# A change to a kernel

A Trainium2 kernel in Tile for eight cores. Each change is traced through the code before it is run; then its result is given, and at the end why.

## The inputs

From the reference program:

~~~python
D_MODEL = 4096
BATCH = 1
SEQ = 256
DEPTH = 1
CHUNK = 64
LEFT_CHUNKS = 8
BAND = LEFT_CHUNKS + 1
ATT_WIDTH = D_MODEL // 2
CONV_WIDTH = D_MODEL - ATT_WIDTH
N_HEADS = 16
HEAD_DIM = ATT_WIDTH // N_HEADS
MAX_REL = 256
CONV_K = 31
PLE_DIM = 256
EPS = 1e-6
NEG_INF = -1e30
IN_COLS = 4 * ATT_WIDTH + 3 * CONV_WIDTH
kernel_name = "hymba_chunked_attn_conformer_conv_block"
_drawn_inputs = setup_float32
def setup_float32(seed: int = 0) -> dict:
    key = jax.random.key(0)
    ks = jax.random.split(key, 20)
    n = jax.random.normal
    f = jnp.float32
    return {
        "x": n(ks[0], (BATCH, SEQ, D_MODEL), f),
        "p": n(ks[1], (DEPTH, BATCH, SEQ, PLE_DIM), f),
        "norm_in_g": 1.0 + 0.05 * n(ks[2], (DEPTH, D_MODEL), f),
        "w_in": n(ks[3], (DEPTH, D_MODEL, IN_COLS), f) * D_MODEL ** -0.5,
        "rel_table": 0.1 * n(ks[4], (DEPTH, N_HEADS, 2 * MAX_REL + 1), f),
        "w_dw": n(ks[5], (DEPTH, CONV_K, CONV_WIDTH), f) * CONV_K ** -0.5,
        "b_dw": 0.02 * n(ks[6], (DEPTH, CONV_WIDTH), f),
        "conv_ln_g": 1.0 + 0.05 * n(ks[7], (DEPTH, CONV_WIDTH), f),
        "conv_ln_b": 0.02 * n(ks[8], (DEPTH, CONV_WIDTH), f),
        "w_pw": n(ks[9], (DEPTH, CONV_WIDTH, CONV_WIDTH), f) * CONV_WIDTH ** -0.5,
        "b_pw": 0.02 * n(ks[10], (DEPTH, CONV_WIDTH), f),
        "attn_out_g": 1.0 + 0.05 * n(ks[11], (DEPTH, ATT_WIDTH), f),
        "conv_out_g": 1.0 + 0.05 * n(ks[12], (DEPTH, CONV_WIDTH), f),
        "w_out": n(ks[13], (DEPTH, D_MODEL, D_MODEL), f) * D_MODEL ** -0.5,
        "ple_norm_g": 1.0 + 0.05 * n(ks[14], (DEPTH, D_MODEL), f),
        "w_ple_gate": n(ks[15], (DEPTH, D_MODEL, D_MODEL), f) * D_MODEL ** -0.5,
        "b_ple_gate": 0.02 * n(ks[16], (DEPTH, D_MODEL), f),
        "w_ple": n(ks[17], (DEPTH, PLE_DIM, D_MODEL), f) * PLE_DIM ** -0.5,
        "final_g": 1.0 + 0.05 * n(ks[18], (D_MODEL,), f),
    }
def setup_float32(seed=0):
    import zlib
    import numpy as np
    out = dict(_drawn_inputs(seed))
    spreads = {}
    factors = {'b_dw': 3.814,
     'conv_ln_g': 2.827,
     'conv_ln_b': 8.0,
     'b_pw': 5.087,
     'attn_out_g': 3.434,
     'conv_out_g': 3.451,
     'ple_norm_g': 27.21,
     'b_ple_gate': 64.0}
    for name, (base, spread) in spreads.items():
        noise = np.random.default_rng([zlib.crc32(name.encode()), seed]).standard_normal(out[name].shape)
        drawn = base * np.exp(spread * noise) if base else spread * noise
        out[name] = __import__('jax').numpy.asarray(drawn.astype(out[name].dtype))
    for name, factor in factors.items():
        out[name] = (out[name] * factor).astype(out[name].dtype)
    return out
def setup_inputs():
    return {k: jnp.asarray(v).astype(jnp.bfloat16) for k, v in setup_float32(0).items()}
~~~

## The kernel

This version passes the check below. Parts that the changes do not touch are left out, as marked.

~~~python
import concourse.bass as bass
import concourse.tile as tile
from concourse import mybir
from concourse.kernels.custom_comms.operand import DstId, remote_transfer
from concourse.libnrt import PhysicalAddress, get_dma_mask_from_physical, logical_to_physical_core_id
from concourse.masks import make_identity
BF = mybir.dt.bfloat16
F32 = mybir.dt.float32
AF = mybir.ActivationFunctionType
ALU = mybir.AluOpType
AX = mybir.AxisListType
ENG = mybir.EngineType
CORES = ("core_a", "core_b", "hbm")
EPS = 1e-6
NEG = -1e30
def input_shard_spec():
    return {
        "rel_table": (None, CORES, None),
        "w_dw": (None, None, CORES),
        "b_dw": (None, CORES),
        "conv_ln_g": (None, CORES),
        "conv_ln_b": (None, CORES),
        "w_pw": (None, None, CORES),
        "b_pw": (None, CORES),
        "attn_out_g": (None, CORES),
        "conv_out_g": (None, CORES),
        "w_out": (None, None, CORES),
        "ple_norm_g": (None, CORES),
        "w_ple_gate": (None, None, CORES),
        "b_ple_gate": (None, CORES),
        "w_ple": (None, None, CORES),
        "final_g": (CORES,),
    }
def kernel(tc: tile.TileContext, ins: dict, outs: list) -> None:
    nc = tc.nc
    out = outs[0]
# ... lines 37 to 43 left out
def _body(tc, nc, ins, out, cp, wp, sb, pp):
    x = ins["x"][0]
    w_in = ins["w_in"][0]
    def ct(shape, dt, name):
        return cp.tile(shape, dt, name=name, tag=name)
    def wt(shape, dt, name, tag=None, bufs=1):
        return sb.tile(shape, dt, name=name, tag=tag or name, bufs=bufs)
    def acc(name):
        return pp.tile([128, 512], F32, name=name, tag="acc", bufs=5)
    def trp(shape, dt, name):
        return pp.tile(shape, dt, name=name, tag="tr", bufs=3)
    def wchunk(shape, name):
        return wp.tile(shape, BF, name=name, tag="w", bufs=19)
    st_all = ct([128, 8, 4], F32, "st_all")
    s_full = ct([128, 8, 514], BF, "s_all")
    s_all = s_full[:, :, 0:512]
    ya_full = ct([128, 8, 520], BF, "ya_all")
    ya_all = ya_full[:, :, 0:516]
    yc_full = ct([128, 8, 520], BF, "yc_all")
    yc_all = yc_full[:, :, 0:516]
    xo = ct([128, 12 * 256 + 4], BF, "xo")
    xr = ct([128, 12 * 256 + 4], BF, "xr")
    h1_all = ct([128, 8, 514], BF, "h1_all")
    h_all = [s_full, h1_all]
    o_all = [ya_full[:], yc_full[:]]
    with (
        tc.manual_schedule(engines={ENG.PE, ENG.SP, ENG.DVE, ENG.Activation, ENG.Pool}),
        tc.collective(
            replica_groups=[list(range(8))],
            shared_outs=[t[:] for t in (xr, st_all, s_full, ya_full, yc_full, h1_all)],
            sems=10,
        ) as cc,
    ):
        def exchange(i, dst, src):
            inc = cc.remote_dma_broadcast_einops(
                dst[:].bitcast(mybir.dt.uint16) if dst.dtype == BF else dst[:], src[:].bitcast(mybir.dt.uint16) if src.dtype == BF else src[:], remote_sem=cc.sems[i], repeat="R p f -> S p R f"
            )
            cc.wait_inc(cc.sems[i], inc, acquire=[dst[:]])
        vec0 = ct([20, 128], BF, "vec0")
        warm = ct([128, 512], BF, "warm")
        nc.vector.memset(warm[:], 0.0)
        wps = acc("warm_ps")
        def warm_up(n):
            for _ in range(n):
                nc.tensor.matmul(wps[:], lhsT=warm[:, 0:128], rhs=warm[:], start=True, stop=True)
        warm_up(5)
        ident = ct([128, 128], BF, "ident")
        make_identity(nc, ident[:])
        xs, wa = [], []
        def load_x(ci):
            xc = wt([128, 2, 512], BF, f"xs{ci}", "xs", 5)
            cols = slice(ci * 512, ci * 512 + 512) if ci < 2 else bass.ds(own0 + (ci - 2) * 512, 512)
            (nc.scalar if ci < 2 else nc.sync).dma_start(out=xc[:], in_=x[:, cols].rearrange("(t p) k -> p t k", p=128))
            if ci == 0:
                nc.scalar.dma_start(out=vec0[0:8, :], in_=ins["norm_in_g"][0, 0:1024].rearrange("(a b) -> a b", b=128))
            xs.append(xc)
        def rows_of(ci):
            return ci * 512 if ci < 2 else own0 + (ci - 2) * 512 if ci < 5 else oth0 + (ci - 5) * 512
        def w_rows(ci, n, col):
            r = rows_of(ci)
            return w_in[slice(r, r + n) if ci < 2 else bass.ds(r, n), bass.ds(pid * 256 + col, 256)].rearrange("(c p) n -> p c n", p=128)
        def gate_dma(dma, behind):
            if behind is not None:
                tc.add_manual_dep(dma.ins, behind.ins.name, mybir.DependencyInfo(mybir.DependencyClass.Sync, mybir.DependencyReason.DATA),
                                  reason="the exchange goes first")
        def load_wa(ci, behind=None):
            wc = wchunk([128, 4, 512], f"wa{ci}")
            for g in range(2):
                if ci == 0:
                    for c in (2 * g, 2 * g + 1):
                        rows = w_in[c * 128:(c + 1) * 128, bass.ds(pid * 256 + 8192, 256)]
                        rows = bass.AP(rows.tensor, rows.offset, [rows.ap[0], [2048, 2], [1, 256]])
                        nc.sync.dma_start(out=wc[:, c, :].rearrange("p (g n) -> p g n", n=256), in_=rows)
                    continue
                if ci != 5:
                    gate_dma(nc.sync.dma_start(out=wc[:, :, g * 256:(g + 1) * 256], in_=w_rows(ci, 512, 8192 + 2048 * g)), None if g else behind)
            wa.append(wc)
            if ci == 5:
                load_wa5(0)
        def load_wa5(half, behind=None):
            for g in range(2):
                rows = w_in[bass.ds(rows_of(5) + half * 256, 256), bass.ds(pid * 256 + 8192 + 2048 * g, 256)]
                gate_dma(nc.sync.dma_start(out=wa[5][:, 2 * half:2 * half + 2, g * 256:(g + 1) * 256], in_=rows.rearrange("(c p) n -> p c n", p=128)),
                         None if g else behind)
# ... lines 128 to 131 left out
        pid = nc.sync.partition_id()
# ... lines 133 to 135 left out
        for ci in range(5):
            if ci > 1:
                load_x(ci)
            if ci != 2:
                load_wa(ci if ci < 2 else ci - 1)
            if ci == 1:
                nc.sync.dma_start(out=vec0[8:20, :], in_=ins["norm_in_g"][0, bass.ds(own0, 1536)].rearrange("(a b) -> a b", b=128))
        load_wa(4)
        load_wa(5)
        omsg = [ct([128, 520], BF, f"omsg{t}") for t in range(2)]
        for m in omsg:
            nc.gpsimd.memset(m[:, 516:518].bitcast(F32), 0.0)
            nc.gpsimd.memset(m[:, 518:520].bitcast(F32), 4096 * EPS / 8)
        antid = ct([128, 128], BF, "antid")
        nc.gpsimd.memset(antid[:], 0.0)
        nc.gpsimd.affine_select(out=antid[:], in_=antid[:], compare_op=ALU.not_equal, fill=1.0,
                                base=-127, pattern=[[1, 128]], channel_multiplier=1)
        for t in (ya_full, yc_full):
            nc.gpsimd.memset(t[:, :, 516:520], 0.0)
        onesb = ct([128, 1], BF, "onesb")
        nc.vector.memset(onesb[:], 1.0)
        mhalf = ct([128, 2], F32, "mhalf")
        nc.vector.memset(mhalf[:], -0.5)
        vec1 = ct([78, 128], BF, "vec1")
        nc.gpsimd.dma_start(out=vec1[0:62, :], in_=ins["w_dw"][0].rearrange("k (j p) -> (k j) p", p=128))
        row = 62
        vrow = {}
        for nm in ("b_dw", "conv_ln_g", "conv_ln_b", "b_pw", "attn_out_g", "conv_out_g", "ple_norm_g"):
            n = ins[nm].shape[1] // 128
            nc.gpsimd.dma_start(out=vec1[row:row + n, :], in_=ins[nm][0].rearrange("(a b) -> a b", b=128))
            vrow[nm] = row
            row += n
        def load_in(name, base, behind=None, cs=range(4), tiles=None):
            tiles = [] if tiles is None else tiles
            for c in cs:
                t = wchunk([128, 8, 256], f"{name}{c}")
                for lo, ci in ((0, 4), (4, 5)) if c == 2 else ((0, 2 * c),):
                    n = 4 if c == 2 else 8
                    gate_dma(nc.sync.dma_start(out=t[:, lo:lo + n, :], in_=w_rows(ci, n * 128, base)), behind if c == cs[0] and lo == 0 else None)
                tiles.append(t)
            return lambda kt: tiles[kt // 8][:, kt % 8, :]
        def load_512(name, w, cs, behind=None):
            for c in cs:
                t = wchunk([128, 4, 512], f"{name}{c}")
                gate_dma(nc.sync.dma_start(out=t[:], in_=w[c * 512:(c + 1) * 512, :].rearrange("(c p) n -> p c n", p=128)), behind if c == cs[0] else None)
                big[name].append(t)
        def load_gate(side, cs, behind=None):
            for c in cs:
                if side == 0:
                    big["wg"].append(wchunk([128, 4, 512], f"wg{c}"))
                cols = slice(side * 256, side * 256 + 256)
                gate_dma(nc.sync.dma_start(out=big["wg"][c][:, :, cols], in_=ins["w_ple_gate"][0, c * 512:(c + 1) * 512, cols].rearrange("(c p) n -> p c n", p=128)),
                         behind if c == cs[0] else None)
        big = {"wo": [], "wg": []}
        wo = lambda kt: big["wo"][kt // 4][:, kt % 4, :]
        wg = lambda kt: big["wg"][kt // 4][:, kt % 4, :]
        xT = [ct([128, 256], BF, f"xT{k}") for k in range(8)]
        for part in (xo, xr):
# ... lines 194 to 196 left out
        gin = ct([128, 20], F32, "gin")
        def load_gin(lo, n):
            gin_ps = trp([128, 20], BF, f"gin_ps{lo}")
            nc.tensor.transpose(gin_ps[:, 0:lo + n], vec0[0:lo + n, :], ident[0:lo + n, 0:lo + n])
            nc.vector.tensor_copy(gin[:, lo:lo + n], gin_ps[:, lo:lo + n])
        def chip_of(arm):
            me = arm.logical % 8
            return me, [logical_to_physical_core_id(arm.logical - me + r, arm.node_id_4 & 1, trn_type="TRN2") for r in range(8)]
        def send_pair():
            u16 = mybir.dt.uint16
            for arm in tc.SwitchCoreId([ENG.Pool], n=256):
                me, chip = chip_of(arm)
                to = PhysicalAddress.from_phys(chip[me ^ 1])
                mask = get_dma_mask_from_physical(chip[me], chip[me ^ 1])
                assert mask == 0xffff
                cc.remote_dma_fused([remote_transfer(
                    dst_ids=[DstId(rid=to.rid, pnc=to.pnc)], dma_engine_mask=mask,
                    remote_sem=cc.sems[9].sem, src=xo[:].bitcast(u16), dst=xr[:].bitcast(u16))])
            cc.wait_inc(cc.sems[9], 16, acquire=[xr[:]])
        def xpose(kt):
            ci, q = kt // 4, kt % 4
            if kt in (0, 8):
                load_gin(kt, 12 if kt else 8)
            tp = trp([128, 256], BF, f"xtp{kt}") if kt < 3 or kt > 7 and kt % 4 < 3 else pp.tile([128, 256], BF, name=f"xtp{kt}", tag="acc", bufs=5)
            for t in range(2):
                nc.tensor.transpose(tp[:, t * 128:(t + 1) * 128], xs[ci][:, t, q * 128:(q + 1) * 128], ident[:])
            to = xT[kt][:] if kt < 8 else xT[kt]
            if kt in (1, 3, 5, 7, 9, 11, 13, 15):
                nc.scalar.activation(to, tp[:], AF.Copy, scale=gin[:, kt:kt + 1])
            else:
                nc.vector.tensor_scalar(out=to, in0=tp[:], scalar1=gin[:, kt:kt + 1], scalar2=None, op0=ALU.mult)
        def squares(ci):
            dst, at = (ssq, ci) if ci < 2 else (ssq_own, ci - 2)
            for t in range(2):
                jk = wt([128, 512], BF, f"sqj{ci}_{t}", "sqj", 2)
                if ci in (1, 3):
                    jk = wt([128, 512], BF, f"sqv{ci}_{t}", "sqv", 1)
                    nc.vector.tensor_tensor_reduce(out=jk[:], in0=xs[ci][:, t, :], in1=xs[ci][:, t, :], scale=1.0, scalar=0.0,
                                                   op0=ALU.mult, op1=ALU.add, accum_out=dst[:, t, at:at + 1])
                else:
                    nc.scalar.activation(jk[:], xs[ci][:, t, :], AF.Square, accum_out=dst[:, t, at:at + 1])
        def rsqrt_cols(name, ssum, n, width=2):
            ms = wt([128, width], F32, name + "_ms")
            nc.vector.tensor_scalar(out=ms[:], in0=ssum, scalar1=1.0 / n, scalar2=EPS, op0=ALU.mult, op1=ALU.add)
            r = wt([128, width], F32, name)
            nc.gpsimd.tensor_tensor(out=r[:], in0=ms[:], in1=mhalf[:, 0:width], op=ALU.pow)
            return r
        def bcast_prep(name, r, w):
            r2 = wt([128, 2, w], BF, name + "_2")
            nc.vector.tensor_copy(r2[:, 0, :], r[:])
            nc.vector.tensor_tensor(out=r2[:, 1, :], in0=r[:], in1=r2[:, 0, :], op=ALU.subtract)
            wide = wt([128, 2 * w, 128], BF, name + "_w")
            nc.vector.tensor_copy(wide[:], r2[:].rearrange("p a b -> p (a b)").unsqueeze(2).broadcast_to([128, 2 * w, 128]))
            return wide
        def bcast_rows(ps, wide, w):
            for i in range(w):
                for part in range(2):
                    nc.tensor.matmul(ps[:, i * 128:(i + 1) * 128], lhsT=wide[:, part * w + i, :], rhs=ident[:],
                                     start=(part == 0), stop=(part == 1))
        hank = [ct([128, 256], BF, f"hank{h}") for h in range(2)]
        p_sb = ct([128, 2, 256], BF, "p_sb")
        b_bc = ct([128, 512], BF, "b_bc")
        gf_bc = ct([128, 512], BF, "gf_bc")
        def load_small():
            for h in range(2):
                base = ins["rel_table"][0, h:h + 1, 129:385]
                ap = bass.AP(base.tensor, base.offset, [[1, 128], [1, 256]])
                nc.sync.dma_start(out=hank[h][:], in_=ap)
            nc.sync.dma_start(out=p_sb[:], in_=ins["p"][0, 0].rearrange("(t p) k -> p t k", p=128))
            nc.sync.dma_start(out=b_bc[:], in_=ins["b_ple_gate"][0:1, :].broadcast_to([128, 512]))
            nc.sync.dma_start(out=gf_bc[:], in_=ins["final_g"][:].unsqueeze(0).broadcast_to([128, 512]))
        w = {}
        XT = lambda k: xT[k][:] if k < 8 else xT[k]
        def break_loads():
            w["q"] = load_in("wq", 0)
            w["k"] = load_in("wk", 2048)
            w["v"] = load_in("wv", 4096)
            w["za"] = load_in("wza", 6144)
            load_small()
            w["zc0"] = wchunk([128, 8, 256], "wzc0")
            nc.sync.dma_start(out=w["zc0"][:, 0:4, :], in_=w_rows(0, 512, 12288))
        ag = []
        def ag_mm(k, half=None):
            for i in range(4) if half is None else (2 * half, 2 * half + 1):
                nc.tensor.matmul(ag[i][:, 0:256], lhsT=wa[k // 4][:, k % 4, i * 128:(i + 1) * 128], rhs=XT(k),
                                 start=(k == 0), stop=(k == 31))
        def ag_chunk(ci):
            for half in range(2):
                for kt in range(4 * ci, 4 * ci + 4):
                    ag_mm(kt, half)
        for kt in range(8):
# ... lines 288 to 291 left out
        for kt in range(4):
            ag_mm(kt)
        for kt in range(4, 8):
            ag_mm(kt, 0)
        for kt in range(4, 7):
            ag_mm(kt, 1)
        for kt in range(8, 16):
# ... lines 299 to 303 left out
        for kt in range(8, 12):
# ... lines 305 to 307 left out
        for kt in range(16, 20):
# ... lines 309 to 316 left out
        for ci in range(6, 8):
# ... lines 318 to 321 left out
        for kt in range(20, 32):
            if kt == 24:
                sx = wt([128, 2], F32, "sx")
                nc.vector.tensor_reduce(out=sx[:], in_=ssq[:], axis=AX.X, op=ALU.add)
                for part in (xo, xr):
                    nc.vector.tensor_tensor(out=sx[:], in0=sx[:], in1=part[:, 3072:3076].bitcast(F32), op=ALU.add)
                rx = rsqrt_cols("rx", sx[:], 4096)
                rows_x = bcast_prep("rbx", rx, 2)
            ag_mm(kt)
        wq, wk, wv, wza = w["q"], w["k"], w["v"], w["za"]
        vec_ps = trp([128, 78], BF, "vec_ps")
        nc.tensor.transpose(vec_ps[:], vec1[:], ident[0:78, 0:78])
        vec = ct([128, 78], F32, "vec")
        nc.vector.tensor_copy(vec[:], vec_ps[:])
        hv = ct([128, 4], F32, "hv")
        r0 = vrow["conv_ln_g"]
        nc.vector.tensor_scalar(out=hv[:], in0=vec[:, r0:r0 + 4], scalar1=0.5, scalar2=None, op0=ALU.mult)
        def vcol(nm, j):
            return vec[:, vrow[nm] + j:vrow[nm] + j + 1]
        def proj_T(name, w, j, ps=None, kts=range(32)):
            ps = ps or acc(name)
            for kt in kts:
                nc.tensor.matmul(ps[:, 0:256], lhsT=w(kt)[:, j * 128:(j + 1) * 128], rhs=XT(kt), start=(kt == 0), stop=(kt == 31))
            return ps
        qT, kT, v = [], [], []
        q0 = proj_T("q0", wq, 0, kts=range(6))
        rb_ps = trp([128, 256], F32, "rb_ps")
        bcast_rows(rb_ps, rows_x, 2)
# ... lines 350 to 362 left out
        cpool = ct([128, 256], F32, "cpool")
        ub = ct([128, 2, 256], BF, "ub")
        usq = ct([128, 2, 256], BF, "usq")
        cextra = ct([128, 256], F32, "cextra")
        cpool2 = ct([128, 256], F32, "cpool2")
# ... lines 368 to 378 left out
                    nc.vector.tensor_scalar(out=dst, in0=src, scalar1=w, scalar2=vcol("b_dw", j), op0=ALU.mult, op1=ALU.add)
# ... lines 380 to 393 left out
        for j, (ps, kts) in enumerate(((q0, range(20, 32)), (q1, range(16, 32)))):
# ... lines 395 to 411 left out
        nc.scalar.activation(usq[:, 0, :], cacc[:, 0, :], AF.Square)
        def v_mm(t, ps, kts):
            for kt in kts:
                nc.tensor.matmul(ps[:, 0:256], lhsT=XT(kt)[:, t * 128:(t + 1) * 128], rhs=wv(kt), start=(kt == 0), stop=(kt == 31))
        def v_out(t, ps):
            vt = ct([128, 256], BF, f"v{t}")
            nc.scalar.activation(vt[:], ps[:, 0:256], AF.Copy, scale=rx[:, t:t + 1])
            v.append(vt)
# ... lines 420 to 448 left out
        pT = ct([128, 512], BF, "pT")
# ... lines 450 to 494 left out
        def gated_z(name, w, j, g, between=None):
            if between is None:
                ps = proj_T(f"{name}{j}", w, j)
            else:
                ps = proj_T(f"{name}{j}", w, j, None, range(16))
                between()
                proj_T(f"{name}{j}", w, j, ps, range(16, 32))
            zh = wt([128, 256], F32, f"{name}zh{j}", "f1", 5)
            nc.vector.scalar_tensor_tensor(out=zh[:], in0=ps[:, 0:256], scalar=0.5, in1=rb[:], op0=ALU.mult, op1=ALU.mult)
            th = wt([128, 256], F32, f"{name}th{j}", "th", 2)
            nc.scalar.activation(th[:], zh[:], AF.Tanh)
            zg = wt([128, 256], F32, f"{name}zg{j}", "f1", 5)
            nc.vector.tensor_scalar(out=zg[:], in0=zh[:], scalar1=vcol(g, j), scalar2=None, op0=ALU.mult)
            z = ct([128, 256], F32, f"{name}z{j}")
            nc.vector.scalar_tensor_tensor(out=z[:], in0=th[:], scalar=1.0, in1=zg[:], op0=ALU.add, op1=ALU.mult)
            return z
        def out_message(name, pairs, dst_all, slot, z, bias):
            msg = ct([128, 516], BF, f"msg_{name}")
            sq = wt([128, 512], BF, f"sq_{name}")
# ... lines 514 to 521 left out
            return msg, sq
        def send_message(name, msg, sq, dst_all, slot):
            sp = trp([128, 2], F32, f"sps_{name}")
            for t in range(2):
# ... lines 526 to 549 left out
        PT = {}
# ... lines 551 to 562 left out
        def attend():
# ... lines 564 to 570 left out
            am.extend(out_message("a", O, ya_all, 2, za, None))
        zc = [gated_z("zc", wzc, 0, "conv_out_g", attend)]
        amsg, asq = am
        adone = send_message("a", amsg, asq, ya_all, 2)
        load_512("wo", ins["w_out"][0], range(4, 6), behind=adone)
        xloc = ct([128, 2, 512], BF, "xloc")
        nc.sync.dma_start(out=xloc[:], in_=x[:, bass.ds(pid * 512, 512)].rearrange("(t p) k -> p t k", p=128))
        load_512("wo", ins["w_out"][0], range(6, 7))
        zc.append(gated_z("zc", wzc, 1, "conv_out_g"))
        C = []
        for j in range(2):
            ps = acc(f"pw{j}")
            for kt in range(16):
                nc.tensor.matmul(ps[:, 0:256], lhsT=wpw(kt)[:, j * 128:(j + 1) * 128], rhs=s_all[:, kt // 2, (kt % 2) * 256:(kt % 2 + 1) * 256],
                                 start=(kt == 0), stop=(kt == 15))
            C.append(ps)
        cmsg, csq = out_message("c", C, yc_all, 3, zc, "b_pw")
        def out_proj(name, src, t, k0, ps=None, kts=range(16)):
            ps = ps or acc(name)
            for kt in kts:
                o = (kt % 2) * 256 + t * 128
                nc.tensor.matmul(ps[:], lhsT=src[:, kt // 2, o:o + 128], rhs=wo(k0 + kt), start=(kt == 0), stop=(kt == 15))
            return ps
        def msg_rstd(name, src):
            s = wt([128, 2], F32, name + "_s")
            nc.vector.tensor_reduce(out=s[:], in_=src[:, :, 512:516].bitcast(F32).rearrange("p r c -> p c r"), axis=AX.X, op=ALU.add)
            return rsqrt_cols(name, s[:], 2048)
        ra = msg_rstd("ra", ya_all)
        PA0 = out_proj("pa0", ya_all, 0, 0, kts=range(4))
        cdone = send_message("c", cmsg, csq, yc_all, 3)
        load_512("wo", ins["w_out"][0], range(7, 8), behind=cdone)
        wple = ct([128, 2, 512], BF, "wple")
        nc.sync.dma_start(out=wple[:], in_=ins["w_ple"][0].rearrange("(c p) n -> p c n", p=128))
        load_gate(0, range(6))
        out_proj("pa0", ya_all, 0, 0, PA0, range(4, 16))
        PA1 = out_proj("pa1", ya_all, 1, 0, kts=range(8))
        rc = msg_rstd("rc", yc_all)
        hb, hmsg = [], []
        def h_first(t, PA):
            t1 = wt([128, 512], F32, f"h1_{t}", "big", 2)
            nc.vector.scalar_tensor_tensor(out=t1[:], in0=PA[:], scalar=ra[:, t:t + 1], in1=xloc[:, t, :], op0=ALU.mult, op1=ALU.add)
            return t1
        def h_second(t, PC, t1):
            b = ct([128, 512], BF, f"hb{t}")
            nc.vector.scalar_tensor_tensor(out=b[:], in0=PC[:], scalar=rc[:, t:t + 1], in1=t1[:], op0=ALU.mult, op1=ALU.add)
            hb.append(b)
            m = ct([128, 514], BF, f"hmsg{t}")
            jk = wt([128, 512], BF, f"hj{t}", "sqj", 2)
            nc.scalar.activation(jk[:], b[:], AF.Square, accum_out=m[:, 512:514].bitcast(F32))
            hmsg.append(m)
        def h_send(t):
            tp = trp([128, 512], BF, f"htp{t}")
            for j in range(4):
                cs = slice(j * 128, (j + 1) * 128)
                nc.tensor.transpose(tp[:, cs], hb[t][:, cs], ident[:])
            r0 = vrow["ple_norm_g"]
            nc.vector.tensor_tensor(out=hmsg[t][:, 0:256].rearrange("p (j n) -> p j n", n=128), in0=tp[:, 0:256].rearrange("p (j n) -> p j n", n=128),
                                           in1=vec[:, r0:r0 + 2].unsqueeze(2).broadcast_to([128, 2, 128]), op=ALU.mult)
            for j in range(2, 4):
                cs = slice(j * 128, (j + 1) * 128)
                last = nc.scalar.activation(hmsg[t][:, cs], tp[:, cs], AF.Copy, scale=vcol("ple_norm_g", j))
            exchange(4 + t, h_all[t], hmsg[t])
            return last
        t10 = h_first(0, PA0)
        PC0 = out_proj("pc0", yc_all, 0, 16)
        h_second(0, PC0, t10)
# ... lines 637 to 643 left out
        h_second(1, PC1, t11)
        ple, ple_ps = [], []
        for t in range(2):
            ps = acc(f"ple{t}")
            for c in range(2):
                nc.tensor.matmul(ps[:], lhsT=pT[:, c * 256 + t * 128:c * 256 + (t + 1) * 128], rhs=wple[:, c, :], start=(c == 0), stop=(c == 1))
            ple_ps.append(ps)
        hdone = h_send(1)
        for t in range(2):
            e = ct([128, 512], F32, f"ple{t}")
            nc.scalar.activation(e[:], ple_ps[t][:], AF.Copy, scale=0.5)
            ple.append(e)
        def gate_mm(t, cs, ps, kts):
            for kt in kts:
                j = kt % 4
                nc.tensor.matmul(ps[:, 0:cs.stop - cs.start], lhsT=h_all[t][:, kt // 4, j * 128:(j + 1) * 128], rhs=wg(kt)[:, cs],
                                 start=(kt == 0), stop=(kt == 31))
        def rh_of(t):
            s = wt([128, 1], F32, f"rh{t}_s")
            nc.vector.tensor_reduce(out=s[:], in_=h_all[t][:, :, 512:514].bitcast(F32).rearrange("p r c -> p c r"), axis=AX.X, op=ALU.add)
            return rsqrt_cols(f"rh{t}", s[:], 4096, 1)
        cols = [[slice(0, 256), slice(256, 512)], [slice(0, 128), slice(128, 384), slice(384, 512)]]
        def gate_steps(t, c, ps, rh):
            cs = cols[t][c]
            w = cs.stop - cs.start
            n = f"{t}{c}"
            m = omsg[t]
            gp = wt([128, 256], F32, f"gp{n}", "f1", 5)
            nc.vector.scalar_tensor_tensor(out=gp[:, 0:w], in0=ps[:, 0:w], scalar=rh[:], in1=b_bc[:, cs], op0=ALU.mult, op1=ALU.add)
            th = wt([128, 256], F32, f"gt{n}", "th", 2)
            nc.scalar.activation(th[:, 0:w], gp[:, 0:w], AF.Tanh, scale=0.5)
            yield
            t2 = wt([128, 256], F32, f"t2{n}", "f1", 5)
            nc.vector.scalar_tensor_tensor(out=t2[:, 0:w], in0=th[:, 0:w], scalar=1.0, in1=ple[t][:, cs], op0=ALU.add, op1=ALU.mult)
            h2 = wt([128, 256], F32, f"h2{n}", "f1", 5)
            nc.vector.tensor_tensor(out=h2[:, 0:w], in0=t2[:, 0:w], in1=hb[t][:, cs], op=ALU.add)
            yield
            jk = wt([128, 512], BF, f"oj{n}", "sqj", 2)
            nc.scalar.activation(jk[:, 0:w], h2[:, 0:w], AF.Square, accum_out=m[:, 512 + 2 * c:514 + 2 * c].bitcast(F32))
            yield
            nc.vector.scalar_tensor_tensor(out=m[:, cs], in0=h2[:, 0:w], scalar=64.0, in1=gf_bc[:, cs], op0=ALU.mult, op1=ALU.mult)
        def gate(t, c, ps, rh):
            for _ in gate_steps(t, c, ps, rh):
                pass
        def send_out(t, lo, hi, slot):
            dst, src = o_all[t].bitcast(mybir.dt.uint16), omsg[t][:].bitcast(mybir.dt.uint16)
            for arm in tc.SwitchCoreId([ENG.Pool], n=256):
                me, chip = chip_of(arm)
                to = PhysicalAddress.from_phys(chip[0])
                if me:
                    cc.remote_dma_fused([remote_transfer(
                        dst_ids=[DstId(rid=to.rid, pnc=to.pnc)], dma_engine_mask=get_dma_mask_from_physical(chip[me], chip[0]),
                        remote_sem=cc.sems[slot].sem, src=src[:, lo:hi], dst=dst[:, me, lo:hi])])
                else:
                    nc.gpsimd.tensor_copy(dst[:, 0, lo:hi], src[:, lo:hi])
                    arrivals = sum(bin(get_dma_mask_from_physical(c, chip[0])).count("1") for c in chip[1:])
                    cc.wait_inc(cc.sems[slot], arrivals, acquire=[o_all[t][:, :, lo:hi]])
        def final_rstd(t):
            s = wt([128, 1], F32, f"rf{t}_s")
            nc.vector.tensor_reduce(out=s[:], in_=o_all[t][:, :, 512:520].bitcast(F32), axis=AX.XY, op=ALU.add)
            r = wt([128, 1], F32, f"rf{t}")
            nc.gpsimd.tensor_tensor(out=r[:], in0=s[:], in1=mhalf[:, 0:1], op=ALU.pow)
            return r
        def final_store(t, rf, eng, r0, nr):
            ob = wchunk([128, 4, 512], f"ob{t}_{r0}")
            dst, src = ob[:, 0:nr, :], o_all[t][:, r0:r0 + nr, 0:512]
            if eng == "a":
                nc.scalar.activation(dst, src, AF.Copy, scale=rf[:])
            else:
                (nc.vector if eng == "v" else nc.gpsimd).tensor_scalar(out=dst, in0=src, scalar1=rf[:], scalar2=None, op0=ALU.mult)
            nc.sync.dma_start(out=out[0, t * 128:(t + 1) * 128, r0 * 512:(r0 + nr) * 512], in_=dst, cond=(pid == 0))
        G = {}
        def gate_block(t, c, kts=range(32)):
            if (t, c) not in G:
                G[t, c] = acc(f"g{t}{c}")
            gate_mm(t, cols[t][c], G[t, c], kts)
        load_gate(1, range(2, 8), hdone)
        rh0 = rh_of(0)
        gate_block(0, 0)
        gate(0, 0, G[0, 0], rh0)
        rh1 = rh_of(1)
        gate_block(0, 1, range(8))
        gate_block(1, 0)
        gate(1, 0, G[1, 0], rh1)
        gate_block(0, 1, range(8, 32))
        gate(0, 1, G[0, 1], rh0)
        send_out(0, 0, 520, 6)
        gate_block(1, 1)
        b11 = gate_steps(1, 1, G[1, 1], rh1)
        next(b11)
        next(b11)
        rf0 = final_rstd(0)
        next(b11)
        next(b11, None)
        send_out(1, 0, 384, 7)
        gate_block(1, 2)
        b12 = gate_steps(1, 2, G[1, 2], rh1)
        next(b12)
        final_store(0, rf0, "v", 1, 2)
        final_store(0, rf0, "a", 0, 1)
        for _ in b12:
            pass
        send_out(1, 384, 520, 8)
        final_store(0, rf0, "v", 3, 2)
        final_store(0, rf0, "v", 5, 2)
        final_store(0, rf0, "a", 7, 1)
        rf1 = final_rstd(1)
        final_store(1, rf1, "v", 0, 1)
        final_store(1, rf1, "v", 1, 2)
        final_store(1, rf1, "a", 3, 2)
        final_store(1, rf1, "v", 5, 2)
        final_store(1, rf1, "v", 7, 1)
~~~

## The check

Each version is built for the chip and then run in the instruction-level simulator with its race detector on. The run must end, and the outputs must be finite and agree with the reference within bounds. A version can fail by a data race, a semaphore race, a deadlock, NaN or inf, wrong values, a read of memory that it has not written, or a refusal by the build. The simulator fills memory that was never written with NaN and refuses most reads of bytes that still belong to an earlier tile. Tile gives a tile its slot at its first write; tiles of one tag take their slots in the order in which the code first writes them, while other ready work may be reordered; a deadlock over slots is found when the kernel is built.

## Change 1, to the kernel above

~~~diff
--- before.py
+++ after.py
@@ -13,6 +13,7 @@
 CORES = ("core_a", "core_b", "hbm")
 EPS = 1e-6
 NEG = -1e30
+NB = 80
 def input_shard_spec():
     return {
         "rel_table": (None, CORES, None),
@@ -61,16 +62,18 @@
     ya_all = ya_full[:, :, 0:516]
     yc_full = ct([128, 8, 520], BF, "yc_all")
     yc_all = yc_full[:, :, 0:516]
-    xo = ct([128, 12 * 256 + 4], BF, "xo")
-    xr = ct([128, 12 * 256 + 4], BF, "xr")
+    xor = ct([128, 2 * (12 * 256 + 4)], BF, "xor")
+    xr, xo = xor[:, 0:3076], xor[:, 3076:6152]
     h1_all = ct([128, 8, 514], BF, "h1_all")
     h_all = [s_full, h1_all]
-    o_all = [ya_full[:], yc_full[:]]
+    groups = {"A": (0, 0, 128), "B": (1, 0, NB), "C": (1, NB, 128 - NB)}
+    oc_full = xor[0:128 - NB, 0:8 * 518].rearrange("p (r c) -> p r c", c=518)
+    o_all = {"A": ya_full[:, :, 0:518], "B": yc_full[0:NB, :, 0:518], "C": oc_full}
     with (
         tc.manual_schedule(engines={ENG.PE, ENG.SP, ENG.DVE, ENG.Activation, ENG.Pool}),
         tc.collective(
             replica_groups=[list(range(8))],
-            shared_outs=[t[:] for t in (xr, st_all, s_full, ya_full, yc_full, h1_all)],
+            shared_outs=[t[:] for t in (xor, st_all, s_full, ya_full, yc_full, h1_all)],
             sems=10,
         ) as cc,
     ):
@@ -142,10 +145,8 @@
                 nc.sync.dma_start(out=vec0[8:20, :], in_=ins["norm_in_g"][0, bass.ds(own0, 1536)].rearrange("(a b) -> a b", b=128))
         load_wa(4)
         load_wa(5)
-        omsg = [ct([128, 520], BF, f"omsg{t}") for t in range(2)]
-        for m in omsg:
-            nc.gpsimd.memset(m[:, 516:518].bitcast(F32), 0.0)
-            nc.gpsimd.memset(m[:, 518:520].bitcast(F32), 4096 * EPS / 8)
+        omsg = {g: ct([n, 518], BF, f"omsg{g}") for g, (_, _, n) in groups.items()}
+        nc.gpsimd.memset(omsg["B"][:, 516:518].bitcast(F32), 0.0)
         antid = ct([128, 128], BF, "antid")
         nc.gpsimd.memset(antid[:], 0.0)
         nc.gpsimd.affine_select(out=antid[:], in_=antid[:], compare_op=ALU.not_equal, fill=1.0,
@@ -156,13 +157,14 @@
         nc.vector.memset(onesb[:], 1.0)
         mhalf = ct([128, 2], F32, "mhalf")
         nc.vector.memset(mhalf[:], -0.5)
-        vec1 = ct([78, 128], BF, "vec1")
+        vec1 = ct([86, 128], BF, "vec1")
         nc.gpsimd.dma_start(out=vec1[0:62, :], in_=ins["w_dw"][0].rearrange("k (j p) -> (k j) p", p=128))
         row = 62
         vrow = {}
-        for nm in ("b_dw", "conv_ln_g", "conv_ln_b", "b_pw", "attn_out_g", "conv_out_g", "ple_norm_g"):
-            n = ins[nm].shape[1] // 128
-            nc.gpsimd.dma_start(out=vec1[row:row + n, :], in_=ins[nm][0].rearrange("(a b) -> a b", b=128))
+        for nm in ("b_dw", "conv_ln_g", "conv_ln_b", "b_pw", "attn_out_g", "conv_out_g", "ple_norm_g", "b_ple_gate", "final_g"):
+            v1 = ins[nm][:] if nm == "final_g" else ins[nm][0]
+            n = v1.shape[0] // 128
+            nc.gpsimd.dma_start(out=vec1[row:row + n, :], in_=v1.rearrange("(a b) -> a b", b=128))
             vrow[nm] = row
             row += n
         def load_in(name, base, behind=None, cs=range(4), tiles=None):
@@ -211,8 +213,8 @@
                 assert mask == 0xffff
                 cc.remote_dma_fused([remote_transfer(
                     dst_ids=[DstId(rid=to.rid, pnc=to.pnc)], dma_engine_mask=mask,
-                    remote_sem=cc.sems[9].sem, src=xo[:].bitcast(u16), dst=xr[:].bitcast(u16))])
-            cc.wait_inc(cc.sems[9], 16, acquire=[xr[:]])
+                    remote_sem=cc.sems[9].sem, src=xo.bitcast(u16), dst=xr.bitcast(u16))])
+            cc.wait_inc(cc.sems[9], 16, acquire=[xr])
         def xpose(kt):
             ci, q = kt // 4, kt % 4
             if kt in (0, 8):
@@ -228,9 +230,8 @@
         def squares(ci):
             dst, at = (ssq, ci) if ci < 2 else (ssq_own, ci - 2)
             for t in range(2):
-                jk = wt([128, 512], BF, f"sqj{ci}_{t}", "sqj", 2)
+                jk = wt([128, 512], BF, f"sqj{ci}_{t}", "sqv" if ci in (1, 3) else "sqj", 1 if ci in (1, 3) else 2)
                 if ci in (1, 3):
-                    jk = wt([128, 512], BF, f"sqv{ci}_{t}", "sqv", 1)
                     nc.vector.tensor_tensor_reduce(out=jk[:], in0=xs[ci][:, t, :], in1=xs[ci][:, t, :], scale=1.0, scalar=0.0,
                                                    op0=ALU.mult, op1=ALU.add, accum_out=dst[:, t, at:at + 1])
                 else:
@@ -255,16 +256,12 @@
                                      start=(part == 0), stop=(part == 1))
         hank = [ct([128, 256], BF, f"hank{h}") for h in range(2)]
         p_sb = ct([128, 2, 256], BF, "p_sb")
-        b_bc = ct([128, 512], BF, "b_bc")
-        gf_bc = ct([128, 512], BF, "gf_bc")
         def load_small():
             for h in range(2):
                 base = ins["rel_table"][0, h:h + 1, 129:385]
                 ap = bass.AP(base.tensor, base.offset, [[1, 128], [1, 256]])
                 nc.sync.dma_start(out=hank[h][:], in_=ap)
             nc.sync.dma_start(out=p_sb[:], in_=ins["p"][0, 0].rearrange("(t p) k -> p t k", p=128))
-            nc.sync.dma_start(out=b_bc[:], in_=ins["b_ple_gate"][0:1, :].broadcast_to([128, 512]))
-            nc.sync.dma_start(out=gf_bc[:], in_=ins["final_g"][:].unsqueeze(0).broadcast_to([128, 512]))
         w = {}
         XT = lambda k: xT[k][:] if k < 8 else xT[k]
         def break_loads():
@@ -329,13 +326,16 @@
                 rows_x = bcast_prep("rbx", rx, 2)
             ag_mm(kt)
         wq, wk, wv, wza = w["q"], w["k"], w["v"], w["za"]
-        vec_ps = trp([128, 78], BF, "vec_ps")
-        nc.tensor.transpose(vec_ps[:], vec1[:], ident[0:78, 0:78])
-        vec = ct([128, 78], F32, "vec")
+        vec_ps = trp([128, 86], BF, "vec_ps")
+        nc.tensor.transpose(vec_ps[:], vec1[:], ident[0:86, 0:86])
+        vec = ct([128, 86], F32, "vec")
         nc.vector.tensor_copy(vec[:], vec_ps[:])
         hv = ct([128, 4], F32, "hv")
         r0 = vrow["conv_ln_g"]
         nc.vector.tensor_scalar(out=hv[:], in0=vec[:, r0:r0 + 4], scalar1=0.5, scalar2=None, op0=ALU.mult)
+        bh, gf = ct([128, 4], F32, "bh"), ct([128, 4], F32, "gf")
+        for t_, nm, c in ((bh, "b_ple_gate", 0.5), (gf, "final_g", 64.0)):
+            nc.vector.tensor_scalar(out=t_[:], in0=vec[:, vrow[nm]:vrow[nm] + 4], scalar1=c, scalar2=None, op0=ALU.mult)
         def vcol(nm, j):
             return vec[:, vrow[nm] + j:vrow[nm] + j + 1]
         def proj_T(name, w, j, ps=None, kts=range(32)):
@@ -577,6 +577,7 @@
         nc.sync.dma_start(out=xloc[:], in_=x[:, bass.ds(pid * 512, 512)].rearrange("(t p) k -> p t k", p=128))
         load_512("wo", ins["w_out"][0], range(6, 7))
         zc.append(gated_z("zc", wzc, 1, "conv_out_g"))
+        nc.gpsimd.memset(oc_full, 1.0)
         C = []
         for j in range(2):
             ps = acc(f"pw{j}")
@@ -605,7 +606,7 @@
         out_proj("pa0", ya_all, 0, 0, PA0, range(4, 16))
         PA1 = out_proj("pa1", ya_all, 1, 0, kts=range(8))
         rc = msg_rstd("rc", yc_all)
-        hb, hmsg = [], []
+        hb, hmsg, hT = [], [], []
         def h_first(t, PA):
             t1 = wt([128, 512], F32, f"h1_{t}", "big", 2)
             nc.vector.scalar_tensor_tensor(out=t1[:], in0=PA[:], scalar=ra[:, t:t + 1], in1=xloc[:, t, :], op0=ALU.mult, op1=ALU.add)
@@ -630,6 +631,8 @@
                 cs = slice(j * 128, (j + 1) * 128)
                 last = nc.scalar.activation(hmsg[t][:, cs], tp[:, cs], AF.Copy, scale=vcol("ple_norm_g", j))
             exchange(4 + t, h_all[t], hmsg[t])
+            hT.append(cp.tile([128, 4, 128], BF, name=f"hT{t}", tag=("usq", "pTx")[t]))
+            nc.scalar.copy(hT[t][:], tp[:].rearrange("p (j n) -> p j n", n=128))
             return last
         t10 = h_first(0, PA0)
         PC0 = out_proj("pc0", yc_all, 0, 16)
@@ -645,111 +648,156 @@
         ple, ple_ps = [], []
         for t in range(2):
             ps = acc(f"ple{t}")
-            for c in range(2):
-                nc.tensor.matmul(ps[:], lhsT=pT[:, c * 256 + t * 128:c * 256 + (t + 1) * 128], rhs=wple[:, c, :], start=(c == 0), stop=(c == 1))
+            for j in range(4):
+                for c in range(2):
+                    nc.tensor.matmul(ps[:, j * 128:(j + 1) * 128], lhsT=wple[:, c, j * 128:(j + 1) * 128], rhs=pT[:, c * 256 + t * 128:c * 256 + (t + 1) * 128],
+                                     start=(c == 0), stop=(c == 1))
             ple_ps.append(ps)
         hdone = h_send(1)
         for t in range(2):
-            e = ct([128, 512], F32, f"ple{t}")
-            nc.scalar.activation(e[:], ple_ps[t][:], AF.Copy, scale=0.5)
+            e = ct([128, 4, 128], F32, f"ple{t}")
+            nc.scalar.activation(e[:], ple_ps[t][:].rearrange("p (j n) -> p j n", n=128), AF.Copy, scale=0.5)
             ple.append(e)
-        def gate_mm(t, cs, ps, kts):
-            for kt in kts:
-                j = kt % 4
-                nc.tensor.matmul(ps[:, 0:cs.stop - cs.start], lhsT=h_all[t][:, kt // 4, j * 128:(j + 1) * 128], rhs=wg(kt)[:, cs],
-                                 start=(kt == 0), stop=(kt == 31))
         def rh_of(t):
             s = wt([128, 1], F32, f"rh{t}_s")
             nc.vector.tensor_reduce(out=s[:], in_=h_all[t][:, :, 512:514].bitcast(F32).rearrange("p r c -> p c r"), axis=AX.X, op=ALU.add)
             return rsqrt_cols(f"rh{t}", s[:], 4096, 1)
-        cols = [[slice(0, 256), slice(256, 512)], [slice(0, 128), slice(128, 384), slice(384, 512)]]
-        def gate_steps(t, c, ps, rh):
-            cs = cols[t][c]
-            w = cs.stop - cs.start
-            n = f"{t}{c}"
-            m = omsg[t]
-            gp = wt([128, 256], F32, f"gp{n}", "f1", 5)
-            nc.vector.scalar_tensor_tensor(out=gp[:, 0:w], in0=ps[:, 0:w], scalar=rh[:], in1=b_bc[:, cs], op0=ALU.mult, op1=ALU.add)
-            th = wt([128, 256], F32, f"gt{n}", "th", 2)
-            nc.scalar.activation(th[:, 0:w], gp[:, 0:w], AF.Tanh, scale=0.5)
+        def rh_row(t, r):
+            wide = bcast_prep(f"rhw{t}", r, 1)
+            ps = trp([128, 128], F32, f"rhp{t}")
+            bcast_rows(ps, wide, 1)
+            row = ct([128, 128], F32, f"rhr{t}")
+            nc.vector.tensor_copy(row[:], ps[:])
+            return row
+        mT = [cp.tile([128, 4, 128], BF, name=f"mT{t}", tag=tag) for t, tag in enumerate(("cpool", "cpool2"))]
+        sqT = [cp.tile([128, 4, 128], BF, name=f"sqT{t}", tag=tag) for t, tag in enumerate(("cextra", "ub"))]
+        def gate_mm(t, t0, n, js, ps, kts=range(32)):
+            for i, j in enumerate(js):
+                for kt in kts:
+                    o = (kt % 4) * 128 + t0
+                    nc.tensor.matmul(ps[:, i * n:(i + 1) * n], lhsT=wg(kt)[:, j * 128:(j + 1) * 128], rhs=h_all[t][:, kt // 4, o:o + n],
+                                     start=(kt == 0), stop=(kt == 31))
+        def gate(t, t0, n, js, ps, row):
+            nm, nj = f"{t}{t0}{js[0]}", len(js)
+            jt = (slice(None), slice(js[0], js[0] + nj), slice(t0, t0 + n))
+            def f1(name):
+                return wt([128, 256], F32, name + nm, "f1", 5)[:, 0:nj * n].rearrange("p (j n) -> p j n", n=n)
+            gp, th = f1("gp"), wt([128, 256], F32, f"gt{nm}", "th", 2)[:, 0:nj * n].rearrange("p (j n) -> p j n", n=n)
+            nc.vector.tensor_tensor(out=gp, in0=ps[:, 0:nj * n].rearrange("p (j n) -> p j n", n=n),
+                                    in1=row[:, t0:t0 + n].unsqueeze(1).broadcast_to([128, nj, n]), op=ALU.mult)
+            for i, j in enumerate(js):
+                nc.scalar.activation(th[:, i, :], gp[:, i, :], AF.Tanh, bias=bh[:, j:j + 1], scale=0.5)
             yield
-            t2 = wt([128, 256], F32, f"t2{n}", "f1", 5)
-            nc.vector.scalar_tensor_tensor(out=t2[:, 0:w], in0=th[:, 0:w], scalar=1.0, in1=ple[t][:, cs], op0=ALU.add, op1=ALU.mult)
-            h2 = wt([128, 256], F32, f"h2{n}", "f1", 5)
-            nc.vector.tensor_tensor(out=h2[:, 0:w], in0=t2[:, 0:w], in1=hb[t][:, cs], op=ALU.add)
-            yield
-            jk = wt([128, 512], BF, f"oj{n}", "sqj", 2)
-            nc.scalar.activation(jk[:, 0:w], h2[:, 0:w], AF.Square, accum_out=m[:, 512 + 2 * c:514 + 2 * c].bitcast(F32))
-            yield
-            nc.vector.scalar_tensor_tensor(out=m[:, cs], in0=h2[:, 0:w], scalar=64.0, in1=gf_bc[:, cs], op0=ALU.mult, op1=ALU.mult)
-        def gate(t, c, ps, rh):
-            for _ in gate_steps(t, c, ps, rh):
-                pass
-        def send_out(t, lo, hi, slot):
-            dst, src = o_all[t].bitcast(mybir.dt.uint16), omsg[t][:].bitcast(mybir.dt.uint16)
+            t2, h2 = f1("t2"), f1("h2")
+            nc.vector.scalar_tensor_tensor(out=t2, in0=th, scalar=1.0, in1=ple[t][jt], op0=ALU.add, op1=ALU.mult)
+            nc.vector.tensor_tensor(out=h2, in0=t2, in1=hT[t][jt], op=ALU.add)
+            nc.vector.tensor_tensor(out=mT[t][jt], in0=h2, in1=gf[:, js[0]:js[0] + nj].unsqueeze(2).broadcast_to([128, nj, n]), op=ALU.mult)
+            if n == 128:
+                nc.scalar.activation(sqT[t][jt], h2, AF.Square)
+            else:
+                nc.vector.tensor_tensor(out=sqT[t][jt], in0=h2, in1=h2, op=ALU.mult)
+        def pack(g, js, part, fast=False):
+            t, t0, n = groups[g]
+            m, nj = omsg[g], len(js)
+            tp = trp([128, 256], BF, f"otp{g}{part}")
+            ss = trp([128, 1], F32, f"oss{g}{part}")
+            for i, j in enumerate(js):
+                nc.tensor.transpose(tp[0:n, i * 128:(i + 1) * 128], mT[t][:, j, t0:t0 + n], ident[:])
+            for i, j in enumerate(js):
+                nc.tensor.matmul(ss[0:n, :], lhsT=sqT[t][:, j, t0:t0 + n], rhs=onesb[:], start=(i == 0), stop=(i == nj - 1))
+            dst = m[:, js[0] * 128:(js[0] + nj) * 128]
+            if fast:
+                nc.vector.tensor_copy(dst, tp[0:n, 0:nj * 128])
+            else:
+                nc.scalar.copy(dst, tp[0:n, 0:nj * 128])
+            nc.vector.tensor_scalar(out=m[:, 512 + 2 * part:514 + 2 * part].bitcast(F32), in0=ss[0:n, :], scalar1=0.0 if part else 4096 * EPS / 8, scalar2=None, op0=ALU.add)
+        def send_out(g, slot):
+            dst, src = o_all[g].bitcast(mybir.dt.uint16), omsg[g][:].bitcast(mybir.dt.uint16)
             for arm in tc.SwitchCoreId([ENG.Pool], n=256):
                 me, chip = chip_of(arm)
                 to = PhysicalAddress.from_phys(chip[0])
                 if me:
                     cc.remote_dma_fused([remote_transfer(
                         dst_ids=[DstId(rid=to.rid, pnc=to.pnc)], dma_engine_mask=get_dma_mask_from_physical(chip[me], chip[0]),
-                        remote_sem=cc.sems[slot].sem, src=src[:, lo:hi], dst=dst[:, me, lo:hi])])
+                        remote_sem=cc.sems[slot].sem, src=src, dst=dst[:, me, :])])
                 else:
-                    nc.gpsimd.tensor_copy(dst[:, 0, lo:hi], src[:, lo:hi])
+                    nc.gpsimd.tensor_copy(dst[:, 0, :], src)
                     arrivals = sum(bin(get_dma_mask_from_physical(c, chip[0])).count("1") for c in chip[1:])
-                    cc.wait_inc(cc.sems[slot], arrivals, acquire=[o_all[t][:, :, lo:hi]])
-        def final_rstd(t):
-            s = wt([128, 1], F32, f"rf{t}_s")
-            nc.vector.tensor_reduce(out=s[:], in_=o_all[t][:, :, 512:520].bitcast(F32), axis=AX.XY, op=ALU.add)
-            r = wt([128, 1], F32, f"rf{t}")
-            nc.gpsimd.tensor_tensor(out=r[:], in0=s[:], in1=mhalf[:, 0:1], op=ALU.pow)
+                    cc.wait_inc(cc.sems[slot], arrivals, acquire=[o_all[g]])
+        def final_rstd(g):
+            n = groups[g][2]
+            s = wt([n, 1], F32, f"rf{g}_s")
+            nc.vector.tensor_reduce(out=s[:], in_=o_all[g][:, :, 512:518].bitcast(F32), axis=AX.XY, op=ALU.add)
+            r = wt([n, 1], F32, f"rf{g}")
+            nc.gpsimd.tensor_tensor(out=r[:], in0=s[:], in1=mhalf[0:n, 0:1], op=ALU.pow)
             return r
-        def final_store(t, rf, eng, r0, nr):
-            ob = wchunk([128, 4, 512], f"ob{t}_{r0}")
-            dst, src = ob[:, 0:nr, :], o_all[t][:, r0:r0 + nr, 0:512]
+        def final_store(g, rf, eng, r0, nr):
+            t, t0, n = groups[g]
+            ob = wchunk([128, 4, 512], f"ob{g}_{r0}")
+            dst, src = ob[0:n, 0:nr, :], o_all[g][:, r0:r0 + nr, 0:512]
             if eng == "a":
                 nc.scalar.activation(dst, src, AF.Copy, scale=rf[:])
             else:
-                (nc.vector if eng == "v" else nc.gpsimd).tensor_scalar(out=dst, in0=src, scalar1=rf[:], scalar2=None, op0=ALU.mult)
-            nc.sync.dma_start(out=out[0, t * 128:(t + 1) * 128, r0 * 512:(r0 + nr) * 512], in_=dst, cond=(pid == 0))
-        G = {}
-        def gate_block(t, c, kts=range(32)):
-            if (t, c) not in G:
-                G[t, c] = acc(f"g{t}{c}")
-            gate_mm(t, cols[t][c], G[t, c], kts)
+                nc.vector.tensor_scalar(out=dst, in0=src, scalar1=rf[:], scalar2=None, op0=ALU.mult)
+            r = t * 128 + t0
+            nc.sync.dma_start(out=out[0, r:r + n, r0 * 512:(r0 + nr) * 512], in_=dst, cond=(pid == 0))
+        def run(steps):
+            for _ in steps:
+                pass
         load_gate(1, range(2, 8), hdone)
         rh0 = rh_of(0)
-        gate_block(0, 0)
-        gate(0, 0, G[0, 0], rh0)
+        G = {}
+        for k in ("A01", "A2", "D01", "A3"):
+            G[k] = acc("g" + k)
+        gate_mm(0, 0, 128, (0,), G["A01"])
+        row0 = rh_row(0, rh0)
+        gate_mm(0, 0, 128, (1,), G["A01"][:, 128:256])
+        run(gate(0, 0, 128, (0, 1), G["A01"], row0))
+        gate_mm(0, 0, 128, (2,), G["A2"], range(8))
         rh1 = rh_of(1)
-        gate_block(0, 1, range(8))
-        gate_block(1, 0)
-        gate(1, 0, G[1, 0], rh1)
-        gate_block(0, 1, range(8, 32))
-        gate(0, 1, G[0, 1], rh0)
-        send_out(0, 0, 520, 6)
-        gate_block(1, 1)
-        b11 = gate_steps(1, 1, G[1, 1], rh1)
-        next(b11)
-        next(b11)
-        rf0 = final_rstd(0)
-        next(b11)
-        next(b11, None)
-        send_out(1, 0, 384, 7)
-        gate_block(1, 2)
-        b12 = gate_steps(1, 2, G[1, 2], rh1)
-        next(b12)
-        final_store(0, rf0, "v", 1, 2)
-        final_store(0, rf0, "a", 0, 1)
-        for _ in b12:
-            pass
-        send_out(1, 384, 520, 8)
-        final_store(0, rf0, "v", 3, 2)
-        final_store(0, rf0, "v", 5, 2)
-        final_store(0, rf0, "a", 7, 1)
-        rf1 = final_rstd(1)
-        final_store(1, rf1, "v", 0, 1)
-        final_store(1, rf1, "v", 1, 2)
-        final_store(1, rf1, "a", 3, 2)
-        final_store(1, rf1, "v", 5, 2)
-        final_store(1, rf1, "v", 7, 1)
+        gate_mm(1, 0, 128, (0,), G["D01"])
+        row1 = rh_row(1, rh1)
+        gate_mm(1, 0, 128, (1,), G["D01"][:, 128:256])
+        pack("A", (0, 1), 0)
+        run(gate(1, 0, 128, (0, 1), G["D01"], row1))
+        gate_mm(0, 0, 128, (2,), G["A2"], range(8, 32))
+        run(gate(0, 0, 128, (2,), G["A2"], row0))
+        gate_mm(0, 0, 128, (3,), G["A3"])
+        pack("B", (0, 1), 0)
+        pack("C", (0, 1), 0)
+        run(gate(0, 0, 128, (3,), G["A3"], row0))
+        G["B23"] = acc("gB23")
+        gate_mm(1, 0, NB, (2,), G["B23"])
+        pack("A", (2,), 1)
+        ps3 = G["B23"][:, NB:2 * NB]
+        gate_mm(1, 0, NB, (3,), ps3, range(16))
+        pack("A", (3,), 2, True)
+        send_out("A", 6)
+        gate_mm(1, 0, NB, (3,), ps3, range(16, 32))
+        run(gate(1, 0, NB, (2, 3), G["B23"], row1))
+        G["C2"], G["C3"] = acc("gC2"), acc("gC3")
+        gate_mm(1, NB, 128 - NB, (2,), G["C2"])
+        run(gate(1, NB, 128 - NB, (2,), G["C2"], row1))
+        gate_mm(1, NB, 128 - NB, (3,), G["C3"])
+        pack("B", (2, 3), 1)
+        send_out("B", 7)
+        c3 = gate(1, NB, 128 - NB, (3,), G["C3"], row1)
+        next(c3)
+        pack("C", (2,), 1)
+        run(c3)
+        pack("C", (3,), 2, True)
+        send_out("C", 8)
+        rfA = final_rstd("A")
+        final_store("A", rfA, "v", 0, 2)
+        final_store("A", rfA, "v", 2, 2)
+        final_store("A", rfA, "v", 4, 2)
+        final_store("A", rfA, "a", 6, 2)
+        rfB = final_rstd("B")
+        final_store("B", rfB, "v", 0, 2)
+        final_store("B", rfB, "v", 2, 4)
+        final_store("B", rfB, "a", 6, 2)
+        rfC = final_rstd("C")
+        final_store("C", rfC, "v", 0, 2)
+        final_store("C", rfC, "v", 2, 2)
+        final_store("C", rfC, "v", 4, 2)
+        final_store("C", rfC, "a", 6, 2)
~~~

### Trace

1. Hunks in the diff's order.
 - `NB = 80` is new.
 - `xo` and `xr` become halves of one tile `xor` [128, 6152]. `oc_full` is `xor[0:48, 0:4144]` viewed as [48, 8, 518]. `o_all` is keyed A (`ya_full`), B (`yc_full[0:80]`) and C (`oc_full`), and `shared_outs` takes `xor`.
 - `omsg` becomes three 518-column tiles. `vec1` grows from 78 to 86 rows.
 - `send_pair` passes slices, and `squares` loses a spare `sqj` tile.
 - `b_bc` and `gf_bc` go; `bh` and `gf` come as [128, 4] columns.
 - A Pool memset of `oc_full` to 1.0 is added after `zc[1]`.
 - `hT` takes tags `usq` and `pTx`. `mT` takes `cpool` and `cpool2`; `sqT` takes `cextra` and `ub`.
 - The PLE and gate matmuls are transposed, `pack` transposes back, and sending and storing go by group on semaphores 6, 7 and 8.

2. `xor` offsets. `xr` is columns 0:3076 and `xo` is 3076:6152. The sums at `part[:, 3072:3076].bitcast(F32)` start at byte 6144 in `xr` and at 2*(3076+3072) = 12296 in `xo`; both divide by 4. Both names are now access patterns, and every printed use slices or bitcasts them, except `acquire=[xr]`, which passes the pattern itself. Lines 194-196 are left out; the printed `xT[kt]` for kt >= 8 is already used without `[:]`, so it holds slices, which a slice of `xor` also supplies. The pair transfer writes `xr` of the peer and reads only `xo`, so the halves are disjoint.

3. Does `oc_full` fit and align? 8*518 = 4144 columns, under 6152. Row r starts at byte 1036r and its sums at 1036r+1024, both multiples of 4. The F32 view has row step 259 and three words.

4. Does `nc.gpsimd.memset(oc_full, 1.0)` overwrite live data? It covers all 12 `xr` blocks and part of `xo` on partitions 0-47. Readers are the matmuls through `XT`. The last printed ones are `proj_T` inside `gated_z("zc", wzc, 1, ...)`, written just above; later matmuls read `s_all`, `ya_all`, `yc_all`, `pT` and `h_all`. The access history gives the memset a wait on those PE reads. Another reader is the core's own `send_pair` DMA, whose source is `xo`. The peer waits for it with `cc.wait_inc(cc.sems[9], 16, acquire=[xr])`, then computes from `xr` what goes into its attention message. That message is awaited in `exchange` for `ya_all`, written before the memset. `send_message` is partly left out, but `exchange` itself prints its wait. The chain goes DMA read, semaphore 9, peer's message, local wait, memset.

5. Can another core's C message reach core 0 before core 0's memset? A sender issues C after its gate on t=1, whose matmuls read `h_all[1]`, acquired by `exchange(5, ...)` from all cores, core 0 included. Core 0's `hmsg[1]` needs `hb[1]`, which needs `rc`, and `rc` is a Pool `pow` written after the memset. Do consecutive Pool instructions leave that open? The Trainium skill's GPSIMD page warns that one core may start the next instruction while others still write the last. For the `pow` to complete, however, every Q7 core must have finished its share, and each takes instructions in FIFO order; cores 0-2, which own partitions 0-47, passed the memset first. So `rc`'s completion, on which DVE waits, covers the memset.

6. Groups A and B land in `ya_full` and `yc_full`. Core 0's readers there are `out_proj` and `msg_rstd`, which feed `hb` and so precede core 0's message 5. The sends to core 0 follow that message. The zero memsets of 516:520 come early on Pool.

7. Arrivals. Semaphores 6, 7, 8 each get one `send_out`; 9 and 0-5 stay separate. Partition counts are 128, 80 and 48, and `arrivals` still sums mask bits over seven senders. On core 0 Pool waits for A before B; the senders need nothing more from core 0 by then, so no cycle forms.

8. `vec1` rows: 62 + six vectors of 2 + 4 = 78, then `b_ple_gate` 512/128 = 4 and `final_g` 4, making 86. The transpose uses `ident[0:86, 0:86]`, and rows 0-85 are all loaded. `bh` is 0.5b, so Tanh(0.5*gp + 0.5b) equals the old Tanh(0.5*(gp + b)). `gf` carries the 64.

9. Gate by hand. `gate_mm(0, 0, 128, (0,), ...)`: kt=0 has o=0; kt=13 has slot 3, o=128; kt=31 has slot 7, o=384. The output is [gate column, token]. `rh_row` multiplies `wide[p, m] = r[p]` by `ident`, giving r[n] on every row, the right broadcast for tokens along the free dimension. PLE with `lhsT=wple`, `rhs=pT` gives the same orientation, and `hT` is `tp`, the transpose of `hb`, without `ple_norm_g`. The formula (th+1)*0.5*ple + h is kept.

10. Accumulation flags. In PLE four column groups share a bank, each finished before the next start; the PSUM page says start clears bits, not data. A01 and D01 finish columns 0:128 before 128:256 starts. A2 stops after kt 7 and resumes at 8; the work between is D01 and `rhp1`, in other banks. B23 finishes 0:80, then opens 80:160, and kt 16-31 resumes with only `pack` outputs between, in `tr` banks. No open group loses its bits.

11. Slots. `acc` tiles are first written A01, A2, D01, A3, B23, C2, C3. The sixth, C2, reuses A01's slot at the latest, read long before; C3 reuses D01's. `tr` has 3: each `pack` takes two and evacuates both before the next. `f1` takes gp, t2, h2 per gate over 5 slots; only `c3` is suspended, and no other gate runs meanwhile. `w`: 11 `ob` tiles plus the 8 last `wg` tiles make 19 exactly, and the gates are finished anyway. The reused `cp` tags each hold 1024 bytes, as do the new tiles; the printed users of `cpool`, `ub`, `usq` belong to the convolution norm, before `h_send`. `pTx` is not visible in the printed lines.

12. `pack`. Transposing [128, n] gives [n, 128], bf16 in and out, unit step and even length, as the PSUM page asks. `ss` is a [n, 1] fp32 sum. A writes 0:256, 256:384, 384:512 and parts 0, 1, 2. B writes 0:256, 256:512, parts 0 and 1, and 516:518 by memset. C matches A. Every one of 518 columns is written before its send. Part 0 adds 4096*EPS/8, so eight cores add 4096*EPS. Each `pack` follows the `gate` that writes its columns; `pack("C", (3,))` follows `run(c3)`.

13. Operand rules. Every operand starts at partition 0, so 80 and 48 appear only as counts or free offsets. Each DVE instruction has one PSUM tensor at most. Pool touches SBUF only. Tanh bias is an fp32 [128, 1] column. Squares go to bf16 without an accumulator output, and their rounding mostly averages out over 4096 terms.

14. Other cores run `final_rstd` without arrivals. A and B then read the positive attention and convolution sums plus zeros; C reads pairs of bf16 1.0, about 1.002 as fp32, which the memset supplies. All are positive under `pow` -0.5. Stores cover columns 0-7 in each group and rows 0-127, 128-207, 208-255.

15. Weighing. No fault was followed to a failure. The riskiest new access is the C message into `xor`, where `xr` and `xo` lived; it is closed by the memset standing before the `rc` `pow`, through `hb` and `exchange(4 + t, h_all[t], hmsg[t])`. Remaining doubt lies with tag `pTx`, whose other uses, if any, are not visible in the printed lines. The version is expected to pass.

Verdict before the run: it passes the check (chance of passing: 79 in 100).

### Result

The version passed the check.

## Why change 1 passed

A near version failed with a data race:

~~~text
concourse.bass_interp.WorkerRaceCondition: Worker process crashed during simulation: 1 (exit code 1), 3 (exit code 1), 5 (exit code 1), 7 (exit code 1)
Worker 1 raised bass_rust.RaceCondition: Multi-core race on xor_110: prior op issued by core 0, current op issued by core 5 (detected on core 0)
WRITE(xor_110) without proper synchronization with prior op WRITE(xor_110) which is core 0 Pool instruction #51, but this WRITE is only synchronized with core 0 Pool instructions through #50.
Prior Instruction I-1661 :  PL Memset wait:S[collective_9_88]>=16 out=[dt.float32@xor_110_set+256:[[3076, 48], [259, 8], [1, 3]]] mode=Const constant=1065353216  update:S[Pool_88]++1 layer=timed_kernel
[cut]
~~~

From that version to this one:

~~~diff
--- before.py
+++ after.py
@@ -578,4 +578,5 @@
         load_512("wo", ins["w_out"][0], range(6, 7))
         zc.append(gated_z("zc", wzc, 1, "conv_out_g"))
+        nc.gpsimd.memset(oc_full, 1.0)
         C = []
         for j in range(2):
@@ -653,5 +654,4 @@
                                      start=(c == 0), stop=(c == 1))
             ple_ps.append(ps)
-        nc.gpsimd.memset(oc_full[:, :, 512:518].bitcast(F32), 1.0)
         hdone = h_send(1)
         for t in range(2):
~~~

The easiest break is core 0's `nc.gpsimd.memset(oc_full, 1.0)` against another core's C message into the same bytes. A sender's t=1 gate reads `h_all[1]`, so its C message waits for core 0's `exchange(4 + t, h_all[t], hmsg[t])` with t=1. That send's source `hmsg[1]` comes from `hb[1]`, which needs `ra` and `rc`, both Pool `pow` results. With the memset written ahead of `C = []`, both follow it on Pool. A `pow` cannot complete until every Q7 core has finished its share, and by the Trainium skill's GPSIMD page each core starts an instruction only after finishing its share of the one before, so the memset is done.

The near version wrote its memset after those `pow` instructions, just before `hdone = h_send(1)`. Being ahead of the send in program order did not make the message wait for completion. The message says so: core 5's write is "only synchronized with core 0 Pool instructions through #50", while the `PL Memset` is #51. Instruction #50 is likely the `pow` of `rc`. The memset's own wait, `collective_9` at 16, covers only the incoming `xr`.

The deciding rule comes from the code and the message: a remote write is ordered after a local write only if something the sender awaits depends on that write's completion.

On a chip. No chip run of this version is shown, and a pass in the simulator leaves that open.

The trace in hindsight. The forecast was right, and step 5 decided it, through `rc`; `ra` closes it as well.

Step 4 is false in "local wait, memset": `cc.wait_inc` executes nothing and holds no engine by default; later users of the acquired buffer wait. The memset touches no `ya_all`, so that chain does not order the `xo` send's read before it. The simulator reported no race there; which edge orders it is not printed.

Step 7 is false in "Pool waits for A before B": readers of `o_all`, such as `final_rstd`, wait instead. Its finding of no cycle stands.

Step 4 also leaves out the DVE reads of `part[:, 3072:3076]`, which are local accesses that come before the memset in the code. Step 10 is incomplete in "the work between is D01 and `rhp1`": `pack("A", (0, 1), 0)` also stands between the two parts of A2, and its outputs are in `tr` banks, so the conclusion holds. Step 11 names printed users of `cpool` and `ub`, but of its three tags only `usq` has a use printed outside the diff; for the other two only the allocation is shown.

Step 4 leaned on the partly left-out `send_message`; step 11 left `pTx` unseen. The pass settles the `pTx` doubt for the simulator. Recounts of 86 rows, 11 `ob` tiles, 19 slots and row step 259 agree.

To carry over. When a buffer that peers will write remotely gets a new local initialization, check that some message the sender awaits depends on that write's completion, for instance through a later result of the same engine. Being written ahead of the send is not enough.
